# A change to a kernel

A Trainium2 kernel in raw Bass. Each change is traced through the code before it is run; then its result is given, and at the end why.

## The inputs

From the reference program:

~~~python
D_MODEL = 1024
BATCH = 1
SEQ = 256
DEPTH = 1
HEAD_DIM = 64
MOBA_HEADS = 8
MOBA_BLOCK = 256
MOBA_TOPK = 3
MOBA_Q_CHUNK = 16
SWA_Q_HEADS = 8
SWA_KV_HEADS = 2
SWA_WINDOW = 128
MEM_LEN = 256
XATTN_HEADS = 4
XATTN_HEAD_DIM = 128
N_GROUPS = 4
EXPERTS_PER_GROUP = 8
EXPERT_TOPK = 2
D_EXPERT = 256
RMS_EPS = 1e-6
NEG = -1e30
MOBA_WIDTH = MOBA_HEADS * HEAD_DIM
SWA_Q_WIDTH = SWA_Q_HEADS * HEAD_DIM
SWA_KV_WIDTH = SWA_KV_HEADS * HEAD_DIM
IN_SPLITS = (MOBA_WIDTH, MOBA_WIDTH, MOBA_WIDTH,
             SWA_Q_WIDTH, SWA_KV_WIDTH, SWA_KV_WIDTH,
             D_MODEL, D_MODEL)
IN_WIDTH = sum(IN_SPLITS)
kernel_name = "hybrid_moba_swa_gated_hiermoe"
_drawn_inputs = setup_inputs
def setup_inputs(seed: int = 0) -> dict:
    key = jax.random.key(seed)
    ks = jax.random.split(key, 24)
    L, D = DEPTH, D_MODEL
    f32 = jnp.float32
    nrm = lambda k, shape, fan_in: jax.random.normal(k, shape, f32) * (fan_in ** -0.5)
    gain = lambda k, shape: 1.0 + 0.02 * jax.random.normal(k, shape, f32)
    return {
        "x": jax.random.normal(ks[0], (BATCH, SEQ, D), f32),
        "mem": jax.random.normal(ks[1], (BATCH, MEM_LEN, D), f32),
        "mix_norm_g": gain(ks[2], (L, D)),
        "w_in": nrm(ks[3], (L, D, IN_WIDTH), D),
        "moba_out_w": nrm(ks[4], (L, MOBA_WIDTH, D), MOBA_WIDTH),
        "swa_out_w": nrm(ks[5], (L, SWA_Q_WIDTH, D), SWA_Q_WIDTH),
        "swa_sinks": 0.5 * jax.random.normal(ks[6], (L, SWA_Q_HEADS), f32),
        "mix_out_w": nrm(ks[7], (L, D, D), D),
        "xattn_norm_g": gain(ks[8], (L, D)),
        "mem_norm_g": gain(ks[9], (L, D)),
        "xattn_wq": nrm(ks[10], (L, D, XATTN_HEADS * XATTN_HEAD_DIM), D),
        "xattn_wkv": nrm(ks[11], (L, D, 2 * XATTN_HEADS * XATTN_HEAD_DIM), D),
        "xattn_wo": nrm(ks[12], (L, XATTN_HEADS * XATTN_HEAD_DIM, D), XATTN_HEADS * XATTN_HEAD_DIM),
        "ffn_norm_g": gain(ks[13], (L, D)),
        "router_group_w": nrm(ks[14], (L, D, N_GROUPS), D),
        "router_group_b": 0.01 * jax.random.normal(ks[15], (L, N_GROUPS), f32),
        "router_expert_w": nrm(ks[16], (L, D, N_GROUPS * EXPERTS_PER_GROUP), D),
        "router_expert_b": 0.01 * jax.random.normal(ks[17], (L, N_GROUPS * EXPERTS_PER_GROUP), f32),
        "expert_w_gate": nrm(ks[18], (L, N_GROUPS, EXPERTS_PER_GROUP, D, D_EXPERT), D),
        "expert_w_up": nrm(ks[19], (L, N_GROUPS, EXPERTS_PER_GROUP, D, D_EXPERT), D),
        "expert_w_down": nrm(ks[20], (L, N_GROUPS, EXPERTS_PER_GROUP, D_EXPERT, D), D_EXPERT),
        "final_norm_g": gain(ks[21], (D,)),
    }
def setup_inputs(seed=0):
    import zlib
    import numpy as np
    out = dict(_drawn_inputs(seed))
    spreads = {}
    factors = {'xattn_norm_g': 8.0,
     'mem_norm_g': 8.0,
     'router_group_b': 200.0,
     'router_expert_b': 42.488,
     'final_norm_g': 20.814,
     'ffn_norm_g': 8.0}
    for name, (base, spread) in spreads.items():
        noise = np.random.default_rng([zlib.crc32(name.encode()), seed]).standard_normal(out[name].shape)
        drawn = base * np.exp(spread * noise) if base else spread * noise
        out[name] = __import__('jax').numpy.asarray(drawn.astype(out[name].dtype))
    for name, factor in factors.items():
        out[name] = (out[name] * factor).astype(out[name].dtype)
    return out
~~~

## The kernel

This version passes the check below. Parts that the changes do not touch are left out, as marked.

~~~python
from contextlib import ExitStack
import concourse.bass as bass
from concourse import mybir
P = 128
def hybrid_layer(nc, x, mem, mix_norm_g, w_in, moba_out_w, swa_out_w, swa_sinks, mix_out_w, xattn_norm_g,
                 mem_norm_g, xattn_wq, xattn_wkv, xattn_wo, ffn_norm_g, router_group_w, router_group_b,
                 router_expert_w, router_expert_b, expert_w_gate, expert_w_up, expert_w_down,
                 final_norm_g, out):
    F32, F32R = mybir.dt.float32, mybir.dt.float32r
    I32, U32 = mybir.dt.int32, mybir.dt.uint32
    ALU, ACT, AX = mybir.AluOpType, mybir.ActivationFunctionType, mybir.AxisListType
    T, D = x.shape[1], x.shape[2]
    TT, KD = T // P, D // P
    HD, HEADS, WINDOW = 64, 8, 128
    PAIRS = HEADS // 2
    XH = 4
    XSCALE = float(P) ** -0.5
    NG, EPG = expert_w_gate.shape[1], expert_w_gate.shape[2]
    NE, FE = NG * EPG, expert_w_gate.shape[4]
    KF = FE // P
    WIN = 32
    QE = P // WIN
    QUADS = NE // QE
    ROUNDS = T // WIN
    EPS, NEG, BIG = 1e-6, -1e30, -3e38
    UNLISTED = 1000
    CW = 256
    HK = 4
    SK = T + WINDOW
# ... lines 30 to 52 left out
    NC, NH = len(kinds), len(halves)
    at = {k: kinds.index(k) for k in kinds}
# ... lines 55 to 59 left out
        return sum(k not in ON_DVE for k in kinds[:c + 1])
    NW, NS = 3, 3
# ... lines 62 to 70 stand in the diff
        s = slot_of_chunk(i)
        nth = sum(slot_of_chunk(n) == s for n in range(i))
# ... lines 73 to 76 left out
    RUN = 4
# ... lines 78 to 82 left out
    with ctx:
        place = [(nc.sbuf_base + 63) // 64 * 64]
        def region(nbytes):
            place[0] += nbytes
            assert place[0] <= nc.sbuf_usable_end
            return place[0] - nbytes
        def sb(name, shape, dt, offset=None):
            n = 4
            for s in shape[1:]:
# ... lines 92 to 205 stand in the diff
        ACC = ((PO[0], PJ[1]), (PO[1], PT[1]))
        HID_T, SEL_T = PT[0][:, 0:KF * P], SC[1][:, 0:T]
        NT_BANKS = (PT[0], PT[1], SC[0], SC[1])
        NT_BANKS3 = (SC[0], SC[1], PT[1], PO[1])
# ... lines 210 to 216 left out
        c_ident, c_ones, c_misc, c_gain, c_sink_ps, c_sink = (
            sem(n) for n in ("c_ident", "c_ones", "c_misc", "c_gain", "c_sink_ps", "c_sink"))
        c_gain_ps = sem("c_gain_ps")
        hi_done, lo_done, half_done, ev_act, ev_dve = (
            sem(n) for n in ("hi_done", "lo_done", "half_done", "ev_act", "ev_dve"))
        sq_done, ms_done, rs_done, xn_done, x0n_done = (
            sem(n) for n in ("sq_done", "ms_done", "rs_done", "xn_done", "x0n_done"))
        nt_ps, nt_hi, nt_lo = (sem(n) for n in ("nt_ps", "nt_hi", "nt_lo"))
        s_ps, s_bias, s_max, s_exp, s_inv, s_norm, pt_ps, pt_sb, pv_ps, mix_hi, mix_lo = (
            sem(n) for n in ("s_ps", "s_bias", "s_max", "s_exp", "s_inv", "s_norm", "pt_ps", "pt_sb", "pv_ps",
                             "mix_hi", "mix_lo"))
        sig_done, mg_part, mg_sum, mg_hi, mg_lo = (
            sem(n) for n in ("sig_done", "mg_part", "mg_sum", "mg_hi", "mg_lo"))
        xscale_set = sem("xscale_set")
        xs_ps, xs_max, xs_exp, xs_inv, xs_norm, xpt_ps, xpt_act, xpt_dve, xpv_ps, ox_hi, ox_lo = (
            sem(n) for n in ("xs_ps", "xs_max", "xs_exp", "xs_inv", "xs_norm", "xpt_ps", "xpt_act", "xpt_dve",
                             "xpv_ps", "ox_hi", "ox_lo"))
        h3_act, h3_dve, r_ew, r_weight, r_posm, r_slots, w_step, logits_ps = (
# ... lines 235 to 237 left out
        sel_made, gather_ps, moe_x_sb, selT_ps, selT_sb, chunk_used, silu_done, hid_done = (
            sem(n) for n in ("sel_made", "gather_ps", "moe_x_sb", "selT_ps", "selT_sb", "chunk_used",
                             "silu_done", "hid_done"))
        hidT_ps, hidT_sb, y_act, y_dve, y0_ps = (
            sem(n) for n in ("hidT_ps", "hidT_sb", "y_act", "y_dve", "y0_ps"))
# ... lines 243 to 247 left out
        MEM_NORM, X2_NORM, X3_NORM = 1, 2, 3
        V1 = last["vx"]
        def sq_count(n, t):
            return 2 * n + t + 1 if n in (0, MEM_NORM) else 4 + 4 * (n - X2_NORM) + 3 + t
# ... lines 252 to 254 left out
        UNITS = 2 * PAIRS
# ... lines 256 to 260 left out
        def _(sp):
# ... lines 262 to 269 left out
            def load_experts(i, body):
                q, c = divmod(i, MOE_CHUNKS)
                s, e0 = slot_of_chunk(i), (body * BODY_QUADS + q) * QE
                if c < GU_CHUNKS:
                    kh, e = divmod(c, QE)
                    dst = slots[s][:].rearrange("p (j n) -> p j n", j=2)
                    sp.dma_start(dst[:, 0:1], wg_v[kh, :, bass.ds(e0 + e, 1), :]).then_inc(moe_in[s], 16)
                    sp.dma_start(dst[:, 1:2], wu_v[kh, :, bass.ds(e0 + e, 1), :]).then_inc(moe_in[s], 16)
                else:
                    kt, pair = divmod(c - GU_CHUNKS, 2)
                    dst = slots[s][:].rearrange("p (e d) -> p e d", e=2)
                    for i in range(2):
                        sp.dma_start(dst[:, i:i + 1], wd_v[kt, :, bass.ds(e0 + 2 * pair + i, 1), :])\
                            .then_inc(moe_in[s], 16)
            for g in range(NW):
                load_half(g)
            sp.dma_start(gains_moe[:], ffn_norm_g[0].rearrange("(h p r) -> p h r", p=P, r=RUN)).then_inc(gm_in, 16)
            sp.dma_start(mem_raw[:], mem[0].rearrange("(t p) d -> p t d", p=P)).then_inc(mem_in, 16)
            sp.dma_start(wr[:, :, 0:NG], router_group_w[0].rearrange("(k p) n -> p k n", p=P)).then_inc(wr_in, 16)
            sp.dma_start(wr[:, :, NG:NG + NE], router_expert_w[0].rearrange("(k p) n -> p k n", p=P))\
                .then_inc(wr_in, 16)
            prefetched = 0
            for g in range(NW, NH):
                load_half(g)
# ... lines 294 to 327 stand in the diff
            sp.wait_ge(trips_set, 1)
            total = sp.value_load(trips[0:1, 0:1], min_val=BODIES, max_val=BODIES * ROUNDS)
            with sp.Fori(1, total) as body:
                for i in range(BODY_CHUNKS):
                    sp.wait_ge(chunk_used, body * BODY_CHUNKS + previous_user(i) + 1)
                    load_experts(i, body % BODIES)
            sp.wait_ge(sel_made, total * (2 * BODY_QUADS))
# ... lines 335 to 343 left out
        def _(pool):
# ... lines 345 to 351 left out
            for kind in range(2):
                pool.iota(dist[:, kind, 0:P], [[1, P]], base=0, channel_multiplier=-1,
                          allow_small_or_imprecise_dtypes=True).then_inc(c_misc, 1)
                pool.iota(dist[:, kind, P:SK], [[1, T]], base=-P, channel_multiplier=-1,
                          allow_small_or_imprecise_dtypes=True).then_inc(c_misc, 1)
            pool.wait_ge(c_misc, 6)
            for kind in range(2):
                pool.affine_select(out=dist[:, kind, 0:P], in_=dist[:, kind, 0:P], compare_op=ALU.is_ge,
                                   fill=NEG, base=0, pattern=[[-1, P]], channel_multiplier=1).then_inc(c_misc, 1)
                pool.affine_select(out=dist[:, kind, P:SK], in_=dist[:, kind, P:SK], compare_op=ALU.is_ge,
                                   fill=NEG, base=P, pattern=[[-1, T]], channel_multiplier=1).then_inc(c_misc, 1)
            pool.wait_ge(c_misc, 10)
            pool.affine_select(out=dist[:, 1, P:SK], in_=dist[:, 1, P:SK], compare_op=ALU.is_gt, fill=NEG,
# ... lines 365 to 377 stand in the diff
                    pool.tensor_tensor(rnorm[:, n, t:t + 1], mean_eps[:, n, t:t + 1], mhalf[:, 0:1], ALU.pow)\
                        .then_inc(rs_done, 1)
# ... lines 380 to 382 left out
            pool.tensor_tensor(wrg[:], wr[:], gains[:, X3_NORM].unsqueeze(2).broadcast_to([P, KD, NG + NE]),
                               ALU.mult).then_inc(c_misc, 1)
            inverse_root(MEM_NORM)
            for j in range(UNITS):
                pool.wait_ge(s_inv, j + 1)
                for tt in range(TT):
                    cols = slice(0, P) if tt == 0 else slice(P, SK)
                    for hh in range(2):
                        i = 2 * tt + hh
                        pool.tensor_scalar(scores[:, j % 2, hh, cols], scores[:, j % 2, hh, cols],
                                           rinv[:, j % 2, i:i + 1], 1.0, ALU.mult, ALU.mult).then_inc(s_norm, 1)
            inverse_root(X2_NORM)
            for h in range(XH):
                pool.wait_ge(xs_inv, h + 1)
# ... lines 397 to 404 stand in the diff
                nonlocal written
                op.then_inc(w_step, 1)
                written += 1
                pool.wait_ge(w_step, written)
            pool.wait_ge(r_ew, 1)
            for t in range(TT):
                pool.tensor_scalar(wfirst[:, t], iota_e[:], e_idf[:, t, 0:1], ew[:, 0, t:t + 1], ALU.is_equal,
                                   ALU.mult).then_inc(w_step, 1)
# ... lines 413 to 418 left out
        def _(act):
# ... lines 420 to 422 left out
            act.dma_start(sink_row[:], swa_sinks).then_inc(small_in, 16)
            act.dma_start(br[:, 0:NG], router_group_b).then_inc(small_in, 16)
            act.dma_start(br[:, NG:NG + NE], router_expert_b).then_inc(small_in, 16)
            def squares(n, src, t, half, junk=xn):
                cols = slice(half * 512, (half + 1) * 512)
                act.activation(junk[:, t, cols], src, ACT.Square, scale=float(D) ** -0.5,
                               accum_out=mean_sq[:, n, t, half:half + 1]).then_inc(sq_done, 1)
            def whole_squares(n, rows, t):
# ... lines 431 to 442 stand in the diff
                    k = 2 * u + i
                    op = act.activation(hi[:, k], NT_BANKS[u][:, i * T:(i + 1) * T], ACT.Copy,
                                        scale=gains[:, n, k:k + 1])
                op.then_inc(nt_hi, 1)
            def split_hi(g):
                if g >= NH:
                    return
# ... lines 450 to 456 stand in the diff
                act.wait_ge(half_done, 2 * c + 2)
                if k == "qa":
                    op = act.activation(qa[:, 2 * i:2 * i + 2], two, ACT.Copy, scale=float(HD) ** -0.5)
# ... lines 460 to 465 left out
                elif k == "kvb":
                    for g in range(2):
                        for half in range(2):
                            act.activation(kb2[half * HD:(half + 1) * HD, g], src[g * HD:(g + 1) * HD, 0:T], ACT.Copy)
# ... lines 470 to 476 stand in the diff
                elif k == "qx":
                    op = act.activation(qx[:, 2 * i:2 * i + 2], two, ACT.Copy)
# ... lines 479 to 576 left out
            def xexponentials(h):
                act.wait_ge(xs_max, 2 * h + 2)
                for tt in range(TT):
                    act.activation(xprob[:, h, tt], XS_BANKS[h][:, tt * T:(tt + 1) * T], ACT.Exp,
                                   scale=xscale[:, tt:tt + 1], bias=xnmax[:, h, tt:tt + 1],
                                   accum_out=xsum[:, h, tt:tt + 1]).then_inc(xs_exp, 1)
# ... lines 583 to 592 left out
            for h in range(XH):
                if h % 2 == 0:
                    act.wait_ge(xpt_ps, h + 1)
                    if h:
                        act.wait_ge(xpv_ps, h - 1)
                    act.activation(xpT[:, 0], PT[0][:], ACT.Copy).then_inc(xpt_act, 1)
                if h:
                    ox_out_hi(h - 1)
            ox_out_hi(XH - 1)
            split_hi(2 * V1 + 4)
# ... lines 603 to 609 stand in the diff
            for t in range(TT):
                row_squares(X3_NORM, xres, t, 0)
# ... lines 612 to 615 left out
            for t in range(TT):
                act.wait_ge(rs_done, 2 * X3_NORM + t + 1)
                for h in range(2):
                    half = slice(h * (D // 2), (h + 1) * (D // 2))
                    if KH == 2:
                        src = xres[:, t, half].rearrange("p (q r) -> p r q", r=RUN)
                        dst = xg[:, t, half].rearrange("p (r q) -> p r q", r=RUN)
                    else:
                        runs = slice(h * (RUN // 2), (h + 1) * (RUN // 2))
                        src = xres[:, t].rearrange("p (q r) -> p r q", r=RUN)[:, runs]
# ... lines 626 to 628 left out
            for t in range(TT):
                act.activation(g_exp[:, t], g_log[:, t, 0:NG], ACT.Exp, bias=g_neg[:, t:t + 1],
                               accum_out=g_sum[:, t:t + 1]).then_inc(r_exp, 1)
# ... lines 632 to 634 left out
            total = act.value_load(trips[0:1, 0:1], min_val=BODIES, max_val=BODIES * ROUNDS)
            with act.Fori(0, total) as body:
# ... lines 637 to 648 stand in the diff
                    squares(4, ACC[t][half][:], t, half, fin_rows)
# ... lines 650 to 656 stand in the diff
            def means(n, t):
                dve.wait_ge(sq_done, sq_count(n, t))
                dve.tensor_scalar(mean_eps[:, n, t:t + 1], mean_sq[:, n, t, 0:1], mean_sq[:, n, t, 1:2], EPS,
# ... lines 660 to 666 left out
            def unit_lo(n, hi, lo, u):
                dve.wait_ge(nt_hi, 4 * n + u + 1)
                for i in range(2):
                    k = 2 * u + i
                    op = dve.scalar_tensor_tensor(out=lo[:, k], in0=NT_BANKS[u][:, i * T:(i + 1) * T],
                                                  scalar=gains[:, n, k:k + 1], in1=hi[:, k].bitcast(F32),
                                                  op0=ALU.mult, op1=ALU.subtract)
                op.then_inc(nt_lo, 1)
            def split_lo(g):
# ... lines 676 to 682 stand in the diff
                dve.wait_ge(s_ps, j + 1)
                if j >= 2:
                    dve.wait_ge(pt_ps, j - 1)
                for hh in range(2):
                    h = 2 * (j % PAIRS) + hh
                    dve.scalar_tensor_tensor(out=scores[:, b, hh], in0=dist[:, int(swa)], scalar=2.0 ** -(h + 1),
                                             in1=SC[hh][:, 0:SK], op0=ALU.mult, op1=ALU.add).then_inc(s_bias, 1)
# ... lines 690 to 728 left out
            dve.tensor_copy(sinks[:], PO[1][:, 0:HEADS]).then_inc(c_sink, 1)
            dve.tensor_scalar(nsinks[:], PO[1][:, 0:HEADS], -1.0, None, ALU.mult).then_inc(c_gain, 1)
            dve.tensor_copy(br_all[:], PO[1][:, HEADS:HEADS + NG + NE]).then_inc(c_gain, 1)
            dve.wait_ge(c_sink, 1)
            dve.wait_ge(c_gain, 3)
            for c in range(FIRST_UNDER):
                split_lo(2 * c + 2)
# ... lines 736 to 742 stand in the diff
                    bias_and_max(i)
                split_lo(2 * c + 2)
# ... lines 745 to 821 left out
            for h in range(XH):
                if h % 2:
                    dve.wait_ge(xpt_ps, h + 1)
                    if h > 1:
                        dve.wait_ge(xpv_ps, h - 1)
                    dve.tensor_copy(xpT[:, 1], PT[1][:]).then_inc(xpt_dve, 1)
# ... lines 828 to 830 left out
            ox_out_lo(XH - 1)
            split_lo(2 * V1 + 4)
# ... lines 833 to 839 stand in the diff
                dve.wait_ge(half_done, 2 * c + half + 1)
                add_residual((PT if half else PJ)[c % 2], m * CW)
# ... lines 842 to 847 left out
            def mark(ts, op):
                op.then_inc(r_step, 1)
                steps[0] += 1
                for t in ts:
                    done[t] = steps[0]
            def after(ts):
                dve.wait_ge(r_step, max(done[t] for t in ts))
            both_tiles = range(TT)
# ... lines 856 to 908 left out
                                  iota_s, ALU.is_equal).then_inc(sel_made, 1)
            one_hots(slice(0, QE))
# ... lines 911 to 918 stand in the diff
            dve.tensor_scalar(trips[:], nover[:], float(BODIES), float(BODIES), ALU.mult, ALU.add).then_inc(trips_set, 1)
            dve.wait_ge(r_exp, 2 * TT)
# ... lines 921 to 923 left out
            mark(both_tiles, dve.reciprocal(ew[:, 0], den[:]))
            after(both_tiles)
# ... lines 926 to 931 stand in the diff
                for q in range(BODY_QUADS):
                    n = body * BODY_QUADS + q
# ... lines 934 to 961 stand in the diff
            for t in range(TT):
                dve.wait_ge(rs_done, 2 * 4 + t + 1)
                dve.scalar_tensor_tensor(out=fin_rows[:, t, 512:], in0=ACC[t][1][:], scalar=rnorm[:, 4, t:t + 1],
                                         in1=fin_g[:, 512:], op0=ALU.mult, op1=ALU.mult).then_inc(fin_dve, 1)
        @block.tensor
        def _(pe):
# ... lines 968 to 990 left out
            def half_chunk(g, hi, lo, ready=None, before=0, tiles=1):
                c, h = divmod(g, 2)
                kind, b = kinds[c], g % NS
                own = kind in ("merge", "xo")
# ... lines 995 to 1001 left out
                opens, closes = own or h == 0, own or h == 1
                for k in range(HK):
# ... lines 1004 to 1010 stand in the diff
                        start, stop = opens and k == 0 and j == 0, closes and k == HK - 1
                        if kind in ("va", "vx", "mix", "xo"):
# ... lines 1013 to 1020 left out
            def pair_scores(j):
# ... lines 1022 to 1026 left out
                for tt in range(TT):
                    for hh in range(2):
                        rows = slice(hh * HD, (hh + 1) * HD)
# ... lines 1030 to 1140 left out
            half_chunk(X + 3, oxT_hi, oxT_lo)
            transpose_residual(NT_BANKS3, 2, evac_count(NC - 1) - 1)
# ... lines 1143 to 1149 stand in the diff
            logits((0, 1))
            transpose_residual(NT_BANKS3, 3, evac_count(NC - 1))
# ... lines 1152 to 1157 left out
            def copy_residual(half):
                for t in range(TT):
# ... lines 1160 to 1167 stand in the diff
            pe.matmul(LISTED[:, NE:2 * NE], ones_r[:], both[:, 0], start=False, stop=True, skip_group_check=True)\
                .then_inc(pos_ps, 1)
            pe.matmul(COUNTS[:, 0:NE], ones_r[:], both[:, 0], start=True, stop=False)
            pe.matmul(COUNTS[:, 0:NE], ones_r[:], both[:, 1], start=False, stop=True).then_inc(pos_ps, 1)
# ... lines 1172 to 1187 left out
            with pe.Fori(0, total) as body:
                for q in range(BODY_QUADS):
                    n = body * BODY_QUADS + q
                    for k in range(KD):
# ... lines 1192 to 1198 left out
                                pe.wait_ge(moe_in[slot_of_chunk(i)], landed(i, body))
                        for e in range(QE):
# ... lines 1201 to 1213 stand in the diff
                    for k in range(KF):
                        op = pe.transpose(HID_T[:, k * P:(k + 1) * P], hid[:, k * P:(k + 1) * P], ident[:])
# ... lines 1216 to 1220 left out
                    def down(half, kt):
# ... lines 1222 to 1226 left out
                            if half == 1 and e % 2 == 1:
                                op.then_inc(chunk_used, 1)
# ... lines 1229 to 1235 stand in the diff
                    down(0, 0)
                    pe.wait_ge(selT_sb, n + 1)
# ... lines 1238 to 1241 left out
                    pe.wait_ge(y_act, n + 1)
# ... lines 1243 to 1264 left out
    for i, (shape, dtype) in enumerate(_OUTS):
# ... lines 1266 to 1271 left out
~~~

## The check

Each version is built for the chip and then run in the instruction-level simulator with its race detector on. The run must end, and the outputs must be finite and agree with the reference within bounds. A version can fail by a data race, a semaphore race, a deadlock, NaN or inf, wrong values, a read of memory that it has not written, or a refusal by the build. The simulator fills memory that was never written with NaN and refuses most reads of bytes that still belong to an earlier tile.

## Change 1, to the kernel above

~~~diff
--- before.py
+++ after.py
@@ -62,9 +62,9 @@
     GU_CHUNKS, MOE_CHUNKS = KD, KD + KF * 2
     BODY_QUADS = 4
     BODIES, BODY_CHUNKS = QUADS // BODY_QUADS, BODY_QUADS * MOE_CHUNKS
-    SLOTS = 22
+    SLOTS = 24
     def slot_of_chunk(i):
-        return i % SLOTS if i < 2 * SLOTS else i - 2 * SLOTS + 9
+        return i % SLOTS
     def loads_of_slot(s):
         return sum(slot_of_chunk(i) == s for i in range(BODY_CHUNKS))
     def landed(i, body):
@@ -92,114 +92,121 @@
                 n *= s
             offset = region((n + 31) // 32 * 32) if offset is None else offset
             return nc.alloc_sbuf_tensor_at(name, shape, dt, offset=offset)
-        slot_at = [region(8192) for _ in range(11)]
-        mem_raw = sb("mem_raw", [P, TT, D], F32, slot_at[8])
-        mixT_hi = sb("mixT_hi", [P, 2 * PAIRS, T], F32R, slot_at[9])
-        mixT_lo = sb("mixT_lo", [P, 2 * PAIRS, T], F32R, slot_at[10])
+        slot_at = [region(8192) for _ in range(8)]
+        mem_at = region(8192)
+        mem_raw = sb("mem_raw", [P, TT, D], F32, mem_at)
+        kb2 = sb("kb2", [P, 2, T], F32, mem_at)
+        vb = sb("vb", [P, TT, P], F32, mem_at + 2048)
+        probT = sb("probT", [P, 2, SK], F32, mem_at + 3072)
+        r3 = region(16384)
+        gates = sb("gates", [P, 2 * KD, T], F32, r3)
+        wr = sb("wr", [P, KD, NG + NE], F32, r3)
+        mix_at = region(16384)
+        mixT_hi = sb("mixT_hi", [P, 2 * PAIRS, T], F32R, mix_at)
+        mixT_lo = sb("mixT_lo", [P, 2 * PAIRS, T], F32R, mix_at + 8192)
+        h2T_hi = sb("h2T_hi", [P, KD, T], F32R, mix_at)
+        h2T_lo = sb("h2T_lo", [P, KD, T], F32R, mix_at + 8192)
+        r2 = region(16384)
+        qa = sb("qa", [P, PAIRS, T], F32, r2)
+        ka = sb("ka", [P, PAIRS, T], F32, r2 + 4096)
+        va = sb("va", [P, TT, HEADS * HD], F32, r2 + 8192)
+        qb = sb("qb", [P, PAIRS, T], F32, r2 + 12288)
+        memT_hi = sb("memT_hi", [P, KD, T], F32R, r2)
+        memT_lo = sb("memT_lo", [P, KD, T], F32R, r2 + 8192)
+        sc_at = region(8192)
+        scores = sb("scores", [P, 2, 2, SK], F32, sc_at)
+        g_rows = sb("g_rows", [4 * KD, P], F32, sc_at)
+        xprob = sb("xprob", [P, XH, TT, T], F32, sc_at)
         w_at = region(NW * HK * CW * 4)
         w_raw = sb("w_raw", [P, NW, HK, CW], F32, w_at)
-        w_hi = sb("w_hi", [P, NS, HK, CW], F32R)
-        w_lo = sb("w_lo", [P, NS, HK, CW], F32R)
-        xres_at = region(8192)
-        xres = sb("xres", [P, TT, D], F32, xres_at)
-        xn_at = region(8192)
-        xn = sb("xn", [P, TT, D], F32, xn_at)
-        xg = sb("xg", [P, TT, D], F32, xn_at)
+        spare_at = region(4096)
+        ring_at = [region(8192) for _ in range(NS)]
+        w_hi = [sb(f"w_hi{b}", [P, HK, CW], F32R, a) for b, a in enumerate(ring_at)]
+        w_lo = [sb(f"w_lo{b}", [P, HK, CW], F32R, a + 4096) for b, a in enumerate(ring_at)]
         r1 = region(16384)
         hT_hi = sb("hT_hi", [P, KD, T], F32R, r1)
         hT_lo = sb("hT_lo", [P, KD, T], F32R, r1 + 8192)
         mgT_hi = sb("mgT_hi", [P, KD, T], F32R, r1)
         mgT_lo = sb("mgT_lo", [P, KD, T], F32R, r1 + 8192)
-        h2T_hi = sb("h2T_hi", [P, KD, T], F32R, slot_at[9])
-        h2T_lo = sb("h2T_lo", [P, KD, T], F32R, slot_at[10])
         oxT_hi = sb("oxT_hi", [P, XH, T], F32R, r1)
         oxT_lo = sb("oxT_lo", [P, XH, T], F32R, r1 + 8192)
-        r2 = region(16384 + 2048 + 1024)
-        r3 = region(16384)
-        slot_at += [r2, r2 + 8192, r3, r3 + 8192]
-        slot_at += [w_at + 4096 + n * 8192 for n in range(4)] + [r1]
-        qa = sb("qa", [P, PAIRS, T], F32, r2)
-        ka = sb("ka", [P, PAIRS, T], F32, r2 + 4096)
-        va = sb("va", [P, TT, HEADS * HD], F32, r2 + 8192)
-        qb = sb("qb", [P, PAIRS, T], F32, r2 + 12288)
-        kb2 = sb("kb2", [P, 2, T], F32, r2 + 16384)
-        vb = sb("vb", [P, TT, P], F32, r2 + 18432)
-        memT_hi = sb("memT_hi", [P, KD, T], F32R, r2)
-        memT_lo = sb("memT_lo", [P, KD, T], F32R, r2 + 8192)
-        gates = sb("gates", [P, 2 * KD, T], F32, r3)
-        qx = sb("qx", [P, XH, T], F32, r3)
-        kx = sb("kx", [P, XH, T], F32, r3 + 4096)
-        vx = sb("vx", [P, TT, XH * P], F32, r3 + 8192)
-        xpT = sb("xpT", [P, 2, 2 * T], F32, r3 + 12288)
-        sc_at = region(6144 + 3072)
-        scores = sb("scores", [P, 2, 2, SK], F32, sc_at)
-        probT = sb("probT", [P, 2, SK], F32, sc_at + 6144)
-        g_rows = sb("g_rows", [4 * KD, P], F32, sc_at)
-        xprob = sb("xprob", [P, XH, TT, T], F32, sc_at)
-        h3T = sb("h3T", [P, KD, T], F32, sc_at)
-        ones_r = sb("ones_r", [P, P], F32R, sc_at + 8192)
-        below_r = sb("below_r", [P, P], F32R, sc_at + 8192 + 512)
-        slot_at += [sc_at, xres_at]
+        xpT = sb("xpT", [P, 2, 2 * T], F32, r1 + 4096)
+        h3T = [sb(f"h3T{u}", [P, 2, T], F32, r1 + (4096, 6144, 12288, 14336)[u]) for u in range(4)]
+        xres_at = region(8192)
+        xres = sb("xres", [P, TT, D], F32, xres_at)
+        slot_at += [mem_at, r3, r3 + 8192, mix_at, mix_at + 8192, r2, r2 + 8192, sc_at, w_at, w_at + 8192, *ring_at,
+                    r1, r1 + 8192, xres_at]
         slots = [sb(f"moe_slot{s}", [P, 2048], F32, a) for s, a in enumerate(slot_at)]
-        assert len(slots) == SLOTS
-        moe_x = sb("moe_x", [P, KD, P], F32, r1 + 8192)
-        sel = sb("sel", [P, TT, QE, WIN], F32, r1 + 12288)
-        selw = sb("selw", [P, TT, QE, WIN], F32, r1 + 13312)
-        junk3 = [sb(f"junk3{half}", [P, TT, 512], F32, r1 + (8192, 12288)[1 - half]) for half in range(2)]
-        selwT = sb("selwT", [P, T], F32, r1 + 14336)
-        silu_g = sb("silu_g", [P, FE], F32, r1 + 15360)
-        hid = sb("hid", [P, FE], F32, r2 + 16384)
-        hidT = sb("hidT", [P, KF, P], F32, r2 + 17408)
-        fin_g = sb("fin_g", [P, D], F32, slot_at[8])
+        assert len(slots) == SLOTS and spare_at == w_at + 12288
+        xn_at = region(8192)
+        xn = sb("xn", [P, TT, D], F32, xn_at)
+        qx = sb("qx", [P, XH, T], F32, xn_at)
+        kx = sb("kx", [P, XH, T], F32, xn_at + 4096)
+        xg = sb("xg", [P, TT, D], F32, xn_at)
+        own = region(6272)
+        moe_x = sb("moe_x", [P, 4, P], F32, own)
+        y0_sb = sb("y0_sb", [P, 512], F32, own)
+        y1_sb = sb("y1_sb", [P, 512], F32, own + 2048)
+        hid = sb("hid", [P, FE], F32, own + 2048)
+        hidT = sb("hidT", [P, KF, P], F32, own + 2048)
+        selwT = sb("selwT", [P, T], F32, own + 4096)
+        sel = sb("sel", [P, TT, QE, WIN], F32, own + 5120)
+        dist = sb("dist", [P, 2, SK], F32, own)
+        vx = sb("vx", [P, TT, XH * P], F32, own)
+        ones = sb("ones", [P, P], F32, own + 3072)
+        below = sb("below", [P, P], F32, own + 3584)
+        ones_r = sb("ones_r", [P, P], F32R, own + 4096)
+        below_r = sb("below_r", [P, P], F32R, own + 4608)
+        wrg = sb("wrg", [P, KD, NG + NE], F32, own + 5120)
         fin_rows = sb("fin_rows", [P, TT, D], F32, slot_at[0])
-        rt = w_at
-        def small(name, shape, dt=F32):
-            nonlocal rt
-            n = 4
-            for s in shape[1:]:
-                n *= s
-            rt += (n + 31) // 32 * 32
-            assert rt <= w_at + HK * CW * 4
-            return nc.alloc_sbuf_tensor_at(name, shape, dt, offset=rt - (n + 31) // 32 * 32)
+        fin_half = sb("fin_half", [P, TT, 512], F32, slot_at[1])
+        fin_g = sb("fin_g", [P, D], F32, slot_at[2])
+        def packed(at, end):
+            def tile(name, shape, dt=F32):
+                nonlocal at
+                n = 4
+                for s in shape[1:]:
+                    n *= s
+                at += (n + 31) // 32 * 32
+                assert at <= end
+                return nc.alloc_sbuf_tensor_at(name, shape, dt, offset=at - (n + 31) // 32 * 32)
+            return tile
+        small = packed(own, own + 2048)
         logit = small("logit", [P, TT, NE])
         g_log = small("g_log", [P, TT, 8])
         g_top, e_top = small("g_top", [P, TT, 8]), small("e_top", [P, TT, 8])
         g_idx, e_idx = small("g_idx", [P, TT, 8], U32), small("e_idx", [P, TT, 8], U32)
-        g_idf, e_idf = small("g_idf", [P, TT, 8]), small("e_idf", [P, TT, 8])
+        g_idf = small("g_idf", [P, TT, 8])
         g_exp, g_sum, g_neg = small("g_exp", [P, TT, 4]), small("g_sum", [P, TT]), small("g_neg", [P, TT])
         other, e_log = small("other", [P, TT, NG]), small("e_log", [P, TT, NG, EPG])
         e_neg, e2 = small("e_neg", [P, TT]), small("e2", [P, TT])
+        picked, both = small("picked", [P, TT, 2, NE]), small("both", [P, TT, NE], F32R)
+        small = packed(own + 2048, own + 4096)
         den, ew = small("den", [P, TT]), small("ew", [P, 2, TT])
-        picked, both = small("picked", [P, TT, 2, NE]), small("both", [P, TT, NE], F32R)
-        wfirst, wboth = small("wfirst", [P, TT, NE]), small("wboth", [P, TT, NE])
-        posm = small("posm", [P, TT, NE])
+        e_idf = small("e_idf", [P, TT, 8])
+        wfirst = small("wfirst", [P, TT, NE])
         cmax, over, nover = small("cmax", [P, 1]), small("over", [P, 8]), small("nover", [P, 1])
-        trips = small("trips", [P, 1], I32)
+        wboth, posm = sb("wboth", [P, TT, NE], F32), sb("posm", [P, TT, NE], F32)
+        trips = sb("trips", [P, 1], I32)
         ident = sb("ident", [P, P], F32)
-        below = sb("below", [P, P], F32)
-        ones = sb("ones", [P, P], F32)
-        gains = sb("gains", [P, 4, KD], F32)
         gains_moe = sb("gains_moe", [P, KH, RUN], F32)
-        dist_at = region(2 * SK * 4 + KD * (NG + NE) * 4)
-        dist = sb("dist", [P, 2, SK], F32, dist_at)
-        wr = sb("wr", [P, KD, NG + NE], F32, r3)
-        wrg = sb("wrg", [P, KD, NG + NE], F32, dist_at + 2 * SK * 4)
-        y_sb = sb("y_sb", [P, D], F32, dist_at)
-        br, br_all = sb("br", [1, NG + NE], F32), sb("br_all", [P, NG + NE], F32)
-        sink_row = sb("sink_row", [1, HEADS], F32)
-        sinks, nsinks = sb("sinks", [P, HEADS], F32), sb("nsinks", [P, HEADS], F32)
+        br_all = sb("br_all", [P, NG + NE], F32)
         iota_e = sb("iota_e", [P, NE], F32)
-        iota_rw = sb("iota_rw", [P, ROUNDS], F32)
         iota_place = sb("iota_place", [P, WIN], F32)
         mean_sq = sb("mean_sq", [P, 4 + 1, TT, 2], F32)
         mean_eps, rnorm = (sb(n, [P, 4 + 1, TT], F32) for n in ("mean_eps", "rnorm"))
-        xscale = sb("xscale", [P, TT], F32)
         mhalf = sb("mhalf", [P, TT], F32)
-        nmax = sb("nmax", [P, 2, 2, 2], F32)
-        rsum, rinv = sb("rsum", [P, 2, 4], F32), sb("rinv", [P, 2, 4], F32)
-        sink_arg, sink_exp = sb("sink_arg", [P, 2, 4], F32), sb("sink_exp", [P, 2, 4], F32)
-        xmax, xnmax = sb("xmax", [P, XH, TT], F32), sb("xnmax", [P, XH, TT], F32)
-        xsum, xinv = sb("xsum", [P, XH, TT], F32), sb("xinv", [P, XH, TT], F32)
+        br = sb("br", [1, NG + NE], F32, mix_at)
+        sink_row = sb("sink_row", [1, HEADS], F32, mix_at + 256)
+        early = packed(spare_at, spare_at + 4096)
+        gains = early("gains", [P, 4, KD])
+        sinks, nsinks = early("sinks", [P, HEADS]), early("nsinks", [P, HEADS])
+        xscale = early("xscale", [P, TT])
+        nmax = early("nmax", [P, 2, 2, 2])
+        rsum, rinv = early("rsum", [P, 2, 4]), early("rinv", [P, 2, 4])
+        sink_arg, sink_exp = early("sink_arg", [P, 2, 4]), early("sink_exp", [P, 2, 4])
+        xmax, xnmax = early("xmax", [P, XH, TT]), early("xnmax", [P, XH, TT])
+        xsum, xinv = early("xsum", [P, XH, TT]), early("xinv", [P, XH, TT])
         PJ, SC, PT, PO = ([ctx.enter_context(nc.psum_tensor(f"{n}{i}", [P, 512], F32)) for i in range(2)]
                           for n in ("proj", "score", "probt", "attno"))
         LOGIT, LISTED, COUNTS = SC[0], SC[1], PT[0]
@@ -294,34 +301,33 @@
                 if g >= 12 and g % 3 == 0 and prefetched < 8:
                     load_experts(prefetched, 0)
                     prefetched += 1
-                if prefetched == 8 and g > 2 * at["kx"] + 1:
-                    sp.wait_ge(xn_done, 1 + TT)
+                if g == 2 * at["merge"] + 2:
+                    sp.wait_ge(pv_ps, UNITS)
                     load_experts(8, 0)
-                    prefetched = 9
+                if g in (2 * at["kx"] + 4, 2 * at["kx"] + 6):
+                    sp.wait_ge(mg_lo, 4)
+                    load_experts(9 + (g - 2 * at["kx"] - 4) // 2, 0)
                 if g in (2 * V1 + 3, 2 * V1 + 4):
                     sp.wait_ge(half_done, 2 * last["qx"] + 2)
-                    load_experts(prefetched, 0)
-                    prefetched += 1
-            assert prefetched == 11
+                    load_experts(11 + g - 2 * V1 - 3, 0)
+            assert prefetched == 8
             sp.wait_ge(half_done, 2 * V1 + 2)
-            load_experts(11, 0)
-            load_experts(12, 0)
-            sp.wait_ge(xs_ps, XH)
             load_experts(13, 0)
-            sp.wait_ge(xpv_ps, XH)
             load_experts(14, 0)
+            sp.wait_ge(xpt_ps, XH)
+            load_experts(15, 0)
             sp.wait_ge(lo_done, NH)
-            load_experts(15, 0)
-            sp.wait_ge(half_done, NH - 1)
             load_experts(16, 0)
-            sp.wait_ge(half_done, NH)
-            for i in range(17, 20):
-                load_experts(i, 0)
+            load_experts(17, 0)
+            for b in range(NS):
+                sp.wait_ge(half_done, NH - NS + b + 1)
+                load_experts(18 + b, 0)
             sp.wait_ge(logits_ps, 1)
-            load_experts(20, 0)
+            load_experts(21, 0)
+            load_experts(22, 0)
             sp.wait_ge(xg_done, 2 * TT)
             sp.wait_ge(res_copied, 1)
-            load_experts(21, 0)
+            load_experts(23, 0)
             for i in range(SLOTS, BODY_CHUNKS):
                 sp.wait_ge(chunk_used, previous_user(i) + 1)
                 load_experts(i, 0)
@@ -365,13 +371,14 @@
                                base=WINDOW - P, pattern=[[1, T]], channel_multiplier=-1).then_inc(c_misc, 1)
             pool.iota(iota_e[:], [[1, NE]], base=0, channel_multiplier=0,
                       allow_small_or_imprecise_dtypes=True).then_inc(c_misc, 1)
-            pool.iota(iota_rw[:], [[WIN, ROUNDS]], base=UNLISTED, channel_multiplier=0,
-                      allow_small_or_imprecise_dtypes=True).then_inc(c_misc, 1)
             pool.iota(iota_place[:], [[1, WIN]], base=UNLISTED, channel_multiplier=0,
                       allow_small_or_imprecise_dtypes=True).then_inc(c_misc, 1)
             pool.wait_ge(c_ones, 1)
             pool.affine_select(out=below[:], in_=ones[:], compare_op=ALU.is_gt, fill=0.0, base=0,
                                pattern=[[1, P]], channel_multiplier=-1).then_inc(c_misc, 1)
+            pool.wait_ge(c_misc, 14)
+            pool.tensor_copy(ones_r[:], ones[:]).then_inc(c_misc, 1)
+            pool.tensor_copy(below_r[:], below[:]).then_inc(c_misc, 1)
             def inverse_root(n):
                 for t in range(TT):
                     pool.wait_ge(ms_done, 2 * n + t + 1)
@@ -397,8 +404,6 @@
                 for tt in range(TT):
                     pool.tensor_scalar(xprob[:, h, tt], xprob[:, h, tt], xinv[:, h, tt:tt + 1], 1.0,
                                        ALU.mult, ALU.mult).then_inc(xs_norm, 1)
-            pool.tensor_copy(ones_r[:], ones[:]).then_inc(c_misc, 1)
-            pool.tensor_copy(below_r[:], below[:]).then_inc(c_misc, 1)
             inverse_root(X3_NORM)
             written = 0
             def then(op):
@@ -431,12 +436,9 @@
                 act.activation(xn[:, t], rows[:, t], ACT.Square, scale=float(D) ** -0.5,
                                accum_out=mean_sq[:, n, t, 0:1]).then_inc(sq_done, 1)
             def row_squares(n, rows, t, half):
-                src = rows[:, t, half * 512:(half + 1) * 512]
-                if n == X3_NORM:
-                    act.activation(junk3[half][:, t], src, ACT.Square, scale=float(D) ** -0.5,
-                                   accum_out=mean_sq[:, n, t, half:half + 1]).then_inc(sq_done, 1)
-                else:
-                    squares(n, src, t, half)
+                act.activation(PO[0][:], rows[:, t, half * 512:(half + 1) * 512], ACT.Square, scale=float(D) ** -0.5,
+                               accum_out=mean_sq[:, n, t, half:half + 1]).then_inc(sq_done, 1)
+                act.wait_ge(sq_done, 5 + 4 * (n - X2_NORM) + 2 * half + t)
             def unit_hi(n, hi, u):
                 act.wait_ge(nt_ps, 4 * n + u + 1)
                 for i in range(2):
@@ -450,7 +452,7 @@
                 act.wait_ge(w_in_sem[g % NW], 16 * (g // NW + 1))
                 if g >= NS:
                     act.wait_ge(half_done, g - NS + 1)
-                act.activation(w_hi[:, g % NS], w_raw[:, g % NW], ACT.Copy).then_inc(hi_done, 1)
+                act.activation(w_hi[g % NS][:], w_raw[:, g % NW], ACT.Copy).then_inc(hi_done, 1)
             def evacuate(c):
                 k, i, src = kinds[c], kinds[:c].count(kinds[c]), PJ[c % 2]
                 two = src[:].rearrange("p (a n) -> p a n", a=2)
@@ -470,7 +472,7 @@
                     op = act.activation(vb[:], src[:, T:2 * T].rearrange("p (t d) -> p t d", t=TT), ACT.Copy)
                 elif k == "gate":
                     if i == 0:
-                        act.wait_ge(c_misc, 16)
+                        act.wait_ge(c_misc, 17)
                     op = act.activation(gates[:, 2 * i:2 * i + 2], two, ACT.Copy)
                 elif k == "kx":
                     op = act.activation(kx[:, 2 * i:2 * i + 2], two, ACT.Copy)
@@ -603,7 +605,7 @@
             split_hi(2 * V1 + 5)
             def h3_out(u):
                 act.wait_ge(nt_ps, 4 * X3_NORM + u + 1)
-                act.activation(h3T[:, 2 * u:2 * u + 2], NT_BANKS3[u][:].rearrange("p (k q) -> p k q", k=2),
+                act.activation(h3T[u][:], NT_BANKS3[u][:].rearrange("p (k q) -> p k q", k=2),
                                ACT.Copy).then_inc(h3_act, 1)
             h3_out(0)
             act.wait_ge(ev_dve, evac_count(NC - 1) - 2)
@@ -637,12 +639,12 @@
                 for q in range(BODY_QUADS):
                     n = body * BODY_QUADS + q
                     act.wait_ge(chunk_used, n * MOE_CHUNKS + GU_CHUNKS)
-                    act.activation(silu_g[:], PJ[0][:, 0:FE], ACT.Silu).then_inc(silu_done, 1)
+                    act.activation(hid[:], PJ[0][:, 0:FE], ACT.Silu).then_inc(silu_done, 1)
                     act.wait_ge(hidT_ps, n + 1)
                     act.activation(hidT[:], HID_T.rearrange("p (k s) -> p k s", k=KF), ACT.Copy)\
                         .then_inc(hidT_sb, 1)
                     act.wait_ge(y0_ps, n + 1)
-                    act.activation(y_sb[:, 0:512], SC[0][:], ACT.Copy).then_inc(y_act, 1)
+                    act.activation(y0_sb[:], SC[0][:], ACT.Copy).then_inc(y_act, 1)
             for half in range(2):
                 for t in range(TT):
                     act.wait_ge(back_ps[t][half], total * BODY_QUADS)
@@ -650,7 +652,7 @@
             for t in range(TT):
                 act.wait_ge(fin_xg, t + 1)
                 act.wait_ge(rs_done, 2 * 4 + t + 1)
-                act.activation(fin_rows[:, t, 0:512], moe_x[:, 4 * t:4 * t + 4].rearrange("p k s -> p (k s)"), ACT.Copy,
+                act.activation(fin_rows[:, t, 0:512], fin_half[:, t], ACT.Copy,
                                scale=rnorm[:, 4, t:t + 1]).then_inc(fin_act, 1)
         @block.vector
         def _(dve):
@@ -676,7 +678,7 @@
                 if g >= NH:
                     return
                 dve.wait_ge(hi_done, g + 1)
-                dve.tensor_tensor(w_lo[:, g % NS], w_raw[:, g % NW], w_hi[:, g % NS].bitcast(F32), ALU.subtract)\
+                dve.tensor_tensor(w_lo[g % NS][:], w_raw[:, g % NW], w_hi[g % NS][:].bitcast(F32), ALU.subtract)\
                     .then_inc(lo_done, 1)
             def bias_and_max(j):
                 b, swa = j % 2, j >= PAIRS
@@ -736,7 +738,7 @@
                 split_lo(2 * c + 3)
                 if c == 1:
                     normalise(MEM_NORM, mem_raw)
-            dve.wait_ge(c_misc, 16)
+            dve.wait_ge(c_misc, 17)
             for i in range(STEPS):
                 c = FIRST_UNDER + i
                 if i < UNITS:
@@ -833,7 +835,7 @@
             split_lo(2 * V1 + 5)
             def h3_out(u):
                 dve.wait_ge(nt_ps, 4 * X3_NORM + u + 1)
-                dve.tensor_copy(h3T[:, 2 * u:2 * u + 2], NT_BANKS3[u][:].rearrange("p (k q) -> p k q", k=2))\
+                dve.tensor_copy(h3T[u][:], NT_BANKS3[u][:].rearrange("p (k q) -> p k q", k=2))\
                     .then_inc(h3_dve, 1)
             for m in range(4):
                 c, half = at["xo"] + m // 2, m % 2
@@ -911,8 +913,8 @@
             dve.wait_ge(pos_ps, 2)
             mark(both_tiles, dve.tensor_reduce(cmax[:], COUNTS[:, 0:NE], axis=AX.X, op=ALU.max))
             after(both_tiles)
-            mark(both_tiles, dve.tensor_scalar(over[:, 0:ROUNDS - 1], iota_rw[:, 1:ROUNDS], cmax[:], float(UNLISTED),
-                                               ALU.subtract, ALU.is_lt))
+            mark(both_tiles, dve.tensor_scalar(over[:, 0:ROUNDS - 1], iota_e[:, 1:ROUNDS], float(WIN), cmax[:],
+                                               ALU.mult, ALU.is_lt))
             after(both_tiles)
             mark(both_tiles, dve.tensor_reduce(nover[:], over[:, 0:ROUNDS - 1], axis=AX.X, op=ALU.add))
             after(both_tiles)
@@ -926,6 +928,7 @@
             dve.tensor_tensor(ew[:, 1], ew[:, 0], e2[:], ALU.mult).then_inc(r_ew, 1)
             dve.wait_ge(c_gain, 3)
             dve.wait_ge(gm_in, 16)
+            dve.wait_ge(r_ew, 1)
             dve.wait_ge(trips_set, 1)
             total = dve.value_load(trips[0:1, 0:1], min_val=BODIES, max_val=BODIES * ROUNDS)
             with dve.Fori(0, total) as body:
@@ -934,28 +937,28 @@
                     experts = bass.ds((body % BODIES) * (BODY_QUADS * QE) + q * QE, QE)
                     for half in range(2):
                         dve.wait_ge(gather_ps, n * 2 + half + 1)
-                        dve.tensor_tensor(moe_x[:, half * 4:half * 4 + 4],
+                        dve.tensor_tensor(moe_x[:],
                                           SC[half][:].rearrange("p (k s) -> p k s", k=4),
                                           gains_moe[:, half].unsqueeze(2)
                                           .broadcast_to([P, 4, P]), ALU.mult).then_inc(moe_x_sb, 1)
                     dve.wait_ge(r_weight, TT)
-                    dve.tensor_tensor(selw[:], sel[:], wboth[:, :, experts].unsqueeze(3)
+                    dve.tensor_tensor(sel[:], sel[:], wboth[:, :, experts].unsqueeze(3)
                                       .broadcast_to([P, TT, QE, WIN]), ALU.mult).then_inc(sel_made, 1)
                     dve.tensor_scalar(posm[:, :, experts], posm[:, :, experts], -float(WIN), None, ALU.add)\
                         .then_inc(slots_moved, 1)
                     dve.wait_ge(slots_moved, n + 1)
                     dve.wait_ge(silu_done, n + 1)
-                    dve.tensor_tensor(hid[:], silu_g[:], PJ[0][:, FE:2 * FE], ALU.mult).then_inc(hid_done, 1)
+                    dve.tensor_tensor(hid[:], hid[:], PJ[0][:, FE:2 * FE], ALU.mult).then_inc(hid_done, 1)
                     dve.wait_ge(selT_ps, n + 1)
                     dve.tensor_copy(selwT[:], SEL_T).then_inc(selT_sb, 1)
                     next_body = (body + (q + 1) // BODY_QUADS) % BODIES
                     one_hots(bass.ds(next_body * (BODY_QUADS * QE) + (q + 1) % BODY_QUADS * QE, QE))
                     dve.wait_ge(chunk_used, n * MOE_CHUNKS + MOE_CHUNKS)
-                    dve.tensor_copy(y_sb[:, 512:], SC[1][:]).then_inc(y_dve, 1)
+                    dve.tensor_copy(y1_sb[:], SC[1][:]).then_inc(y_dve, 1)
             dve.wait_ge(fin_in, 16)
             for t in range(TT):
                 dve.wait_ge(sq_done, sq_count(X3_NORM, TT - 1) + t + 1)
-                dve.tensor_tensor(moe_x[:, 4 * t:4 * t + 4].rearrange("p k s -> p (k s)"), ACC[t][0][:],
+                dve.tensor_tensor(fin_half[:, t], ACC[t][0][:],
                                   fin_g[:, 0:512], ALU.mult).then_inc(fin_xg, 1)
             for t in range(TT):
                 means(4, t)
@@ -1004,7 +1007,7 @@
                     if ready is not None and k % tiles == 0:
                         pe.wait_ge(ready, before + (k0 + k) // tiles + 1)
                     for j in range(2):
-                        W = (w_hi[:, b, k], w_lo[:, b, k])
+                        W = (w_hi[b][:, k], w_lo[b][:, k])
                         wcol = [w[:, j * P:(j + 1) * P] for w in W]
                         X = (hi[:, k0 + k], lo[:, k0 + k])
                         xcol = [v[:, j * P:(j + 1) * P] for v in X]
@@ -1143,7 +1146,7 @@
             def logits(ks):
                 for k in ks:
                     for t in range(TT):
-                        op = pe.matmul(LOGIT[:, t * 64:t * 64 + NG + NE], h3T[:, k, t * P:(t + 1) * P], wrg[:, k],
+                        op = pe.matmul(LOGIT[:, t * 64:t * 64 + NG + NE], h3T[k // 2][:, k % 2, t * P:(t + 1) * P], wrg[:, k],
                                        start=k == 0 and t == 0, stop=k == KD - 1, skip_group_check=True)
                 return op
             pe.wait_ge(h3_act, 1)
@@ -1160,8 +1163,9 @@
                     op = pe.matmul(ACC[t][half][:], ident[:], xres[:, t, half * 512:(half + 1) * 512], start=True,
                                    stop=True)
                 return op
+            pe.wait_ge(sq_done, sq_count(X3_NORM, TT - 1))
             copy_residual(0)
-            pe.wait_ge(c_misc, 18)
+            pe.wait_ge(c_misc, 17)
             pe.wait_ge(r_mask, 1)
             flat = both[:].rearrange("p t e -> p (t e)")
             pe.matmul(LISTED[:, 0:2 * NE], below_r[:], flat, start=True, stop=False, skip_group_check=True)
@@ -1201,13 +1205,13 @@
                             s = slot_of_chunk(q * MOE_CHUNKS + kh * QE + e)
                             both_w = slots[s][:].rearrange("p (j r f) -> p r j f", j=2, r=RUN)
                             op = pe.matmul(PJ[0][e * WIN:(e + 1) * WIN, :].rearrange("p (j f) -> p j f", j=2),
-                                           moe_x[:, k, e * WIN:(e + 1) * WIN], both_w[:, r],
+                                           moe_x[:, k % 4, e * WIN:(e + 1) * WIN], both_w[:, r],
                                            start=k == 0, stop=k == KD - 1)
                             if r == RUN - 1:
                                 op.then_inc(chunk_used, 1)
                     pe.wait_ge(sel_made, n * 2 + 2)
                     for t in range(TT):
-                        op = pe.transpose(SEL_T[:, t * P:(t + 1) * P], selw[:, t].rearrange("p e s -> p (e s)"),
+                        op = pe.transpose(SEL_T[:, t * P:(t + 1) * P], sel[:, t].rearrange("p e s -> p (e s)"),
                                           ident[:])
                     op.then_inc(selT_ps, 1)
                     pe.wait_ge(hid_done, n + 1)
@@ -1229,7 +1233,7 @@
                         return op
                     def back_to_tokens(t, half):
                         pe.matmul(ACC[t][half][:], selwT[:, t * P:(t + 1) * P],
-                                  y_sb[:, half * 512:(half + 1) * 512], start=False, stop=True,
+                                  (y0_sb, y1_sb)[half][:], start=False, stop=True,
                                   skip_group_check=True).then_inc(back_ps[t][half], 1)
                     pe.wait_ge(hidT_sb, n + 1)
                     down_loaded(0)
~~~

### Trace

1. Hunks in order.
   - `SLOTS` 22→24, slot map `i % SLOTS`.
   - SBUF layout redone: `mem_at`, `r3`, `mix_at`, `r2`, `sc_at`, `w_at`, `ring_at`, `r1`, `xres_at` become slots 8–23. `own` (6272 bytes) stacks `moe_x`, `y0_sb`, `y1_sb`, `hid`, `hidT`, `selwT`, `sel`, routing temporaries, `dist`, `vx`, `ones`, `below`, `wrg`. `early` goes in the 4096 spare bytes.
   - SP: prefetch waits rearranged.
   - Pool: `iota_rw` dropped, `ones_r`/`below_r` copies moved up; `c_misc` totals 17.
   - ACT: `row_squares` writes `PO[0]`; `silu` writes `hid`; `y0_sb`; `fin_half`.
   - DVE: ring lists, `over` from `iota_e`, wait on `r_ew`, `moe_x` of 4 planes, `sel` scaled in place, `y1_sb`.
   - PE: matching operands, wait on `sq_done`.

2. Space. Large regions: 64+8+16+16+16+8+12+4+24+16+8+8 = 200 KiB = 204800 bytes; `own` 6272 gives 211072. Separate small tiles: `wboth` 256, `posm` 256, `trips` 32, `ident` 512, `gains_moe` 32 (`KH` taken as 2), `br_all` 160, `iota_e` 128, `iota_place` 128, `mean_sq` 96, `mean_eps` 64, `rnorm` 64, `mhalf` 32 = 1760. Total 212832. The Trainium skill's SBUF page puts the usable size at about 208 KiB, so next to nothing remains. The exact end is not printed; the sum is close to it.

3. Slot list: 8 plus 16 entries = 24. Slots 16 and 17 cover `w_at` to `w_at + 16384`, which is `w_raw` plus the spare, and the assert on `spare_at` holds. 48 chunks per body over 24 slots gives exactly two loads each.

4. `c_misc`. The old total of 16 at `wrg` means 11 after the dist selects, 12 `iota_e`, 13 `iota_rw`, 14 `iota_place`, 15 `below`. Now 12, 13, 14; `pool.wait_ge(c_misc, 14)`; 15 and 16 are the copies; 17 is `wrg`. ACT, DVE and PE wait for 17. Consistent.

5. Does `kb2`, `vb` or `probT` overwrite `mem_raw` too soon? Bytes 0–6144 of `mem_at`. DVE runs `normalise(MEM_NORM, mem_raw)` at `c == 1`. A `kvb` chunk of index 3 or more needs a `split_lo` issued after that, and ACT needs its `half_done`. The order in `kinds` is left out. Load 8 waits for `pv_ps` at `UNITS`, after PE's reads.

6. Other prefetches. Slots 11, 12 wait for the last `qx`, which ends the `h2T` reads. Slots 13, 14 wait for the last `vx`, ending `memT`. Slot 15 waits `xpt_ps >= XH`, ending `xprob`. Slots 16, 17 wait `lo_done >= NH`, ending `w_raw`; `early` values are consumed by the attention phases. The ring slots wait for each final `half_done`. Slots 21, 22 wait `logits_ps`, ending `h3T`. The printed waits match the new owners.

7. `row_squares` into `PO[0]`: waits are 5, 6, 7, 8 for X2 and 9 to 12 for X3, matching `sq_count` 12. `copy_residual(0)` writes `PO[0]` only after PE waits for 12. Fp32 into PSUM from ScalarE is legal. Earlier attention reads of `PO[0]` feed the projections these squares depend on. Closed.

8. `over`: `iota_e[:, 1:ROUNDS] * 32 < cmax` is the old `32r + 1000 - cmax < 1000`. Same result.

9. `sel` in place. DVE has waited for `gather_ps` at 2n+2 before scaling, so PE's gather reads are over. `one_hots` for the next quad follows `selT_ps >= n+1`. The two `sel_made` per quad remain.

10. `moe_x` now serves both halves. DVE writes half 1 after `gather_ps` 2n+2. Are PE's reads of half 0 done? Only if PE issues the second gather after the matmuls with k = 0–3. The gather lines inside `for k in range(KD)` are left out; no verdict rests on this.

11. `hid` at `own + 2048`, 1024 bytes. `small` restarts there: `den` 0–32, `ew` 32–64, `e_idf` 64–128, `wfirst` 128–384, `cmax`, `over`, `nover` to 480. All lie under `hid`. The first writer of `hid` is ACT at n = 0: `act.wait_ge(chunk_used, n * MOE_CHUNKS + GU_CHUNKS)`, value 8, then `act.activation(hid[:], PJ[0][:, 0:FE], ACT.Silu)`.

12. Who else uses those bytes then? Pool: after `pool.wait_ge(r_ew, 1)` it writes `wfirst[:, t]` and reads `e_idf[:, t, 0:1]` and `ew[:, 0, t:t + 1]` for t = 0, 1, and its end is told by `r_weight`. Is ACT ordered behind Pool? `chunk_used` 8 comes from PE's gate and up matmuls. Those need `moe_x_sb` 1 and 2 and `moe_in`. DVE raises both `moe_x_sb` counts before `dve.wait_ge(r_weight, TT)`. PE's `sel_made` wait for 2, which does stand behind `r_weight`, follows the gate and up matmuls.

13. Could the new `dve.wait_ge(r_ew, 1)` close it? It is DVE waiting for its own `ew` write, the same event that starts Pool; it says nothing of Pool's end. `trips_set` is raised earlier still. SP's chunk loads show no `r_weight` wait. ACT's lines just before its `value_load` are left out; none of the printed ACT waits names `r_weight`. The old `silu_g` lay in `r1`, away from these bytes, so no such wait was needed. Thus Pool's accesses to `ew`, `e_idf`, `wfirst` and ACT's first `hid` write have no ordering path on the printed lines. In practice Pool's short operations may finish first, but nothing enforces it.

14. Later trips: n = 1's `hid` write follows PE's reads of `hidT` through in-order PE and `chunk_used` 20; `y1_sb` depends on PE placing its return matmuls before the next quad, partly left out. `hidT` over `hid` is closed by `hidT_ps`. `moe_x` over the first `small` block: DVE's own reads are covered by its new wait on `r_ew`, `both` is covered by `pos_ps`, `g_exp` by `r_exp`.

15. Final rows: `fin_rows`, `fin_half`, `fin_g` in slots 0–2, last used by chunks 24–26 of quad 2. SP waits `sel_made >= total * 8`, reached in quad 3. In order.

16. Ranking: the unordered Pool accesses against ACT's `hid` write in the first quad come first; the `moe_x` reuse, if the gathers run ahead, would be the same kind of fault. A data race is forecast, with doubt left by the hidden ACT and PE lines.

Verdict before the run: it fails with a data race (chance of passing: 30 in 100).

### Result

The version failed with a data race.

~~~text
RaceCondition: Single-core race (core 0)
WRITE(hid_118) without proper synchronization with prior op READ(e_idf_150) which is Pool instruction #74, but this WRITE is only synchronized with Pool instructions through #73.
Prior Instruction I-1008 :  PL TensorScalarPtr wait:S[r_ew]>=1 out=[dt.float32@wfirst_151_set:[[64, 128], [1, 32]]] in=[dt.float32@iota_e_161_set:[[32, 128], [1, 32]], dt.float32@e_idf_150_set:[[16, 128], [1, 1]], dt.float32@ew_149_set:[[4, 128], [1, 1]]] op0=AluOpType.is_equal reverse0=False op1=AluOpType.mult reverse1=False apply_transpose=False is_tensor_scalar_addr=False is_scalar_tensor_tensor=False is_tensor_tensor_scan=False negate_second_output=False  update:S[w_step]++1
Current Instruction I-1509 : ACT Activation wait:S[chunk_used]>=R[Activation_tmp_1506] out=[dt.float32@hid_118_set:[[256, 128], [1, 256]]] in=[dt.float32@proj0_set:[[512, 128], [1, 256]], 0, 1, 0] func=ActivationFunctionType.Silu  update:S[silu_done]++1
~~~

## Trying a fix

Steps 11 to 13 found this: ACT's first `hid_118` Silu, I-1509, waits only on `chunk_used`, while Pool #74, I-1008, reads `e_idf_150` there. ACT needs Pool's end, which `r_weight` at `TT` tells; one wait before its loop also covers `ew` and `wfirst`.

~~~diff
--- before.py
+++ after.py
@@ -635,4 +635,5 @@
                 act.activation(e2[:, t:t + 1], e_top[:, t, 1:2], ACT.Exp, bias=e_neg[:, t:t + 1]).then_inc(r_exp, 1)
             act.wait_ge(trips_set, 1)
+            act.wait_ge(r_weight, TT)
             total = act.value_load(trips[0:1, 0:1], min_val=BODIES, max_val=BODIES * ROUNDS)
             with act.Fori(0, total) as body:
~~~

Pool's weight operations end with `r_weight` at `TT`, so every `hid` write now follows their accesses. Pool needs only `r_ew`, which DVE raises after ACT's exponentials, so no deadlock should arise; no count or space changes. The left-out gather and return matmul lines may still hide a reuse race on `moe_x`, `y0_sb` or `y1_sb`, though the first quad reached the Silu without one. A pass is more likely than not. Chance of passing: 77 in 100.

The patched version passed the check.

The run confirms that ACT's added wait closes the reported pair and uncovers no second fault; the patched version was not run on a chip. It cures the race and keeps the new layout. It gives up the overlap of Pool's weight work with ACT's first Silu. That `r_weight` ends that work rests on left-out Pool lines. Moving `dve.wait_ge(r_weight, TT)` ahead of the first `moe_x_sb` increment would likely serve too; no run tested it.

## Why change 1 failed

The rule comes from the Trainium skill's overview: engines run in parallel and meet only through semaphores, so a reuse of bytes needs a path from every earlier read and write of them to the new writer. Before the change `silu_g` at `r1 + 15360` lay away from the routing tiles at `w_at`, and no such path was needed.

On a chip a late Pool would read Silu values as indices or weights, or write `wfirst` into `hid`. Nothing forbids that, though Pool likely finishes first; not run.

The trace in hindsight. The forecast of a data race was right. Steps 11 to 13 decided it and hold: the byte overlap, then the search for a path from Pool's accesses to the Silu, which found `moe_x_sb` raised before the `r_weight` wait.

Recounted: 200 KiB of regions plus 6272 and 1760 bytes give 212832; `chunk_used` 8; the second block's last tile ends at 480; `c_misc` 17; `sq_done` 12.

Steps 5, 10, 13 and 14 leaned on left-out lines. For step 13 the message settles that ACT had no hidden ordering with this Pool read. The possible `moe_x` reuse of step 10 and the `y1_sb` reuse of step 14 stand unchanged in the patched version, where the simulator raised nothing; neither is thereby settled for the chip.

To carry over. When a re-layout moves one engine's output onto temporaries that another engine still reads or writes, follow the new writer's own waits back to those accesses; a wait held by a third engine counts only if it precedes, on that engine, an increment in the chain that releases the writer.
